# A change to a kernel

A Trainium2 kernel in Tile. Each change is traced through the code before it is run; then its result is given, and at the end why.

## The inputs

From the reference program:

~~~python
D_MODEL = 1024
BATCH = 1
SEQ = 2048
DEPTH = 1
GRID_W = 64
CTX_LEN = 256
D_S5 = D_MODEL // 2
D_CONF = D_MODEL - D_S5
D_MIX = D_S5 + D_CONF
S5_GROUP = 16
S5_GROUPS = D_S5 // S5_GROUP
S5_STATE = 64
CONV_K = 31
FFN_K = 3
D_FF = 2816
N_MOD = 6
EPS = 1e-6
LN_EPS = 1e-5
DT_MIN = 1e-3
DT_MAX = 1e-1
C_STD = 0.5
kernel_name = "hymba_style_s5_conformer_dit_block"
_drawn_inputs = setup_inputs
def setup_inputs(seed: int = 0) -> dict:
    key = jax.random.key(seed)
    ks = jax.random.split(key, 32)
    nrm = jax.random.normal
    G, P = S5_GROUPS, S5_STATE
    lam_im0 = math.pi * jnp.arange(P, dtype=jnp.float32)
    return {
        "x": nrm(ks[0], (BATCH, SEQ, D_MODEL), jnp.float32),
        "c": nrm(ks[1], (BATCH, D_MODEL), jnp.float32),
        "ctx": nrm(ks[2], (BATCH, CTX_LEN, D_MODEL), jnp.float32),
        "c_ctx": nrm(ks[3], (D_MODEL,), jnp.float32),
        "norm1_g": 1.0 + 0.05 * nrm(ks[4], (DEPTH, D_MODEL)),
        "norm2_g": 1.0 + 0.05 * nrm(ks[5], (DEPTH, D_MODEL)),
        "w_mod": 0.5 * D_MODEL ** -0.5 * nrm(ks[6], (DEPTH, D_MODEL, N_MOD * D_MODEL)),
        "b_mod": 0.02 * nrm(ks[7], (DEPTH, N_MOD * D_MODEL)),
        "w_in": D_MODEL ** -0.5 * nrm(ks[8], (DEPTH, D_MODEL, D_S5 + 2 * D_CONF)),
        "s5_lam_re": -0.5 + 0.01 * nrm(ks[9], (DEPTH, 2, G, P)),
        "s5_lam_im": lam_im0 + 0.01 * nrm(ks[10], (DEPTH, 2, G, P)),
        "s5_log_dt": jax.random.uniform(ks[11], (DEPTH, 2, G), minval=math.log(DT_MIN), maxval=math.log(DT_MAX)),
        "s5_b_re": (2 * S5_GROUP) ** -0.5 * nrm(ks[12], (DEPTH, 2, G, P, S5_GROUP)),
        "s5_b_im": (2 * S5_GROUP) ** -0.5 * nrm(ks[13], (DEPTH, 2, G, P, S5_GROUP)),
        "s5_c_re": C_STD * nrm(ks[14], (DEPTH, 2, G, S5_GROUP, P)),
        "s5_c_im": C_STD * nrm(ks[15], (DEPTH, 2, G, S5_GROUP, P)),
        "s5_d": nrm(ks[16], (DEPTH, D_S5)),
        "w_glu": D_S5 ** -0.5 * nrm(ks[17], (DEPTH, D_S5, D_S5)),
        "b_glu": 0.02 * nrm(ks[18], (DEPTH, D_S5)),
        "conf_w": CONV_K ** -0.5 * nrm(ks[19], (DEPTH, CONV_K, D_CONF)),
        "conf_b": 0.02 * nrm(ks[20], (DEPTH, D_CONF)),
        "conf_ln_g": 1.0 + 0.05 * nrm(ks[21], (DEPTH, D_CONF)),
        "conf_ln_b": 0.02 * nrm(ks[22], (DEPTH, D_CONF)),
        "w_out": D_MIX ** -0.5 * nrm(ks[23], (DEPTH, D_MIX, D_MODEL)),
        "ffn_w_up": D_MODEL ** -0.5 * nrm(ks[24], (DEPTH, D_MODEL, 2 * D_FF)),
        "ffn_conv_w": FFN_K ** -0.5 * nrm(ks[25], (DEPTH, FFN_K, D_FF)),
        "ffn_conv_b": 0.02 * nrm(ks[26], (DEPTH, D_FF)),
        "ffn_w_down": D_FF ** -0.5 * nrm(ks[27], (DEPTH, D_FF, D_MODEL)),
        "final_g": 1.0 + 0.05 * nrm(ks[28], (D_MODEL,)),
    }
def setup_inputs(seed=0):
    import zlib
    import numpy as np
    out = dict(_drawn_inputs(seed))
    spreads = {}
    factors = {'ctx': 7.474,
     'c_ctx': 8.0,
     'norm1_g': 6.747,
     'norm2_g': 3.493,
     'b_mod': 2.806,
     's5_lam_re': 8.0,
     'b_glu': 8.0,
     'conf_b': 8.0,
     'conf_ln_g': 7.629,
     'conf_ln_b': 8.0,
     'ffn_conv_b': 8.0}
    for name, (base, spread) in spreads.items():
        noise = np.random.default_rng([zlib.crc32(name.encode()), seed]).standard_normal(out[name].shape)
        drawn = base * np.exp(spread * noise) if base else spread * noise
        out[name] = __import__('jax').numpy.asarray(drawn.astype(out[name].dtype))
    for name, factor in factors.items():
        out[name] = (out[name] * factor).astype(out[name].dtype)
    return out
~~~

## The kernel

This version passes the check below. Parts that the changes do not touch are left out, as marked.

~~~python
from contextlib import ExitStack
import numpy as np
import concourse.bass as bass
import concourse.tile as tile
from concourse import mybir
from concourse._compat import with_exitstack
FT = mybir.dt.float32
FR = mybir.dt.float32r
I32 = mybir.dt.int32
AF = mybir.ActivationFunctionType
OP = mybir.AluOpType
PSUM = bass.MemoryType.PSUM
DRAM = bass.MemoryType.DRAM
D = 1024
KT = 8
NQ = 4
TQ = 512
NG = 32
# ... lines 19 to 21 left out
NL = 128
NC_ = 16
NK = NL + NC_
NKX = NK + NC_
NF = 22
W = 64
CK = 31
# ... lines 29 to 37 stand in the diff
COLS = {}
_o = 0
for _n, _w in (("c2", 16), ("bmod", 48), ("n1", 8), ("n2", 8), ("fg", 8), ("bglu", 4), ("cw", 4 * CK),
               ("cb", 4), ("lg", 4), ("lb", 4), ("fw", NF * 3), ("fb", NF)):
    COLS[_n] = (_o, _w)
    _o += _w
NCOL = _o
@with_exitstack
def tile_block(ctx, tc, xl, cxl, wmod, cols, s5p, dcol, eye, win, wglu, wout, wup, wdn, out):
    nc = tc.nc
# ... lines 48 to 61 stand in the diff
        return pp_["ax"].tile([128, 512], FT, name="ax")
    def ps_fl():
        return pp_["fl"].tile([128, 512], FT, name="fl")
    U_d = dr.tile([NG, 16, 16, NK], FT, name="U_d")
    KC_d = dr.tile([NB, 128, 496], FT, name="KC_d")
    WI_d = dr.tile([2, NB, 128, GB * 256], FT, name="WI_d")
# ... lines 68 to 75 stand in the diff
    SY.dma_start(cl, cols)
    def col(n, i=None):
        o, w = COLS[n]
        return cl[:, o:o + w] if i is None else cl[:, o + i:o + i + 1]
    ident = const.tile([128, 128], FT, name="ident")
# ... lines 81 to 83 left out
    on1k = const.tile([128, 128], FT, name="on1k")
    V.memset(on1k, 1.0 / 1024)
    on512 = const.tile([128, 128], FT, name="on512")
    V.memset(on512, 1.0 / 512)
# ... lines 88 to 112 stand in the diff
    scw = const.tile([128, KT, 32], FT, name="scw")
    V.memset(scw, 0.0)
    A.activation(sc2, col("c2"), AF.Silu)
    V.tensor_copy(scw[:, :, 0:2], sc2.rearrange("p (k v) -> p k v", v=2))
    def mod_block(n, pool, fill=False):
        ps = ps_fl() if fill else ps_ax()
# ... lines 119 to 125 stand in the diff
                j = kt % 4
                TE.matmul(ps[32 * j:32 * j + 32, :], lhsT=scw[:, kt, :], rhs=wr[:, k2, :], start=(kt < 4),
                          stop=(kt >= 4), tile_position=(0, 32 * j), skip_group_check=True)
        mr = pool.tile([128, 512], FT, name="mr", bufs=1)
        A.copy(mr, ps)
        pt = ps_fl() if fill else ps_ax()
        for b in range(4):
            TE.transpose(pt[:, b * 128:b * 128 + 128], mr[:, b * 128:b * 128 + 128], ident)
        src = pt.rearrange("p (b j r) -> p b r j", b=4, j=4)[:, :, 0:2, :]
        m = mod[:, 4 * n:4 * n + 4, :]
        V.tensor_reduce(m, src, axis=mybir.AxisListType.X, op=OP.add)
        V.tensor_tensor(m, m, col("bmod")[:, 4 * n:4 * n + 4].unsqueeze(2).to_broadcast([128, 4, 2]), op=OP.add)
    def scale_rows(i, g, blk, v):
        V.scalar_tensor_tensor(gs[:, i, :], mod[:, blk:blk + 8, v], 1.0, col(g), op0=OP.add, op1=OP.mult)
    def split_w(wr, n=1024, tag="w", bufs=None, eng=None):
        h = wp.tile([128, 1024], FR, name=tag + "H", bufs=bufs)
        l = wp.tile([128, 1024], FR, name=tag + "L", bufs=bufs)
# ... lines 143 to 145 left out
    def load_w(src, tag="w", bufs=None, eng=None):
        wr = wp.tile([128, 1024], FT, name="wr", bufs=4)
        SY.dma_start(wr, src)
        return split_w(wr, 1024, tag, bufs, eng)
    def mm3(ps, wh, wl, xh, xlo, first, last):
        TE.matmul(ps, lhsT=wh, rhs=xh, start=first, stop=False)
        TE.matmul(ps, lhsT=wh, rhs=xlo, start=False, stop=False)
        TE.matmul(ps, lhsT=wl, rhs=xh, start=False, stop=last)
    rt = ExitStack()
    cg = rt.enter_context(tc.tile_pool(name="cg", bufs=2, side="right", reuse_waits="tile"))
    tw = ExitStack()
    tbw = tw.enter_context(tc.tile_pool(name="tbw", bufs=1, side="right", reuse_waits="tile"))
    p1 = ExitStack()
    xr_p = p1.enter_context(tc.tile_pool(name="xr_p", bufs=8, reuse_waits="tile"))
    sm = p1.enter_context(tc.tile_pool(name="sm", bufs=2, reuse_waits="tile"))
    tb = p1.enter_context(tc.tile_pool(name="tb", bufs=1, reuse_waits="tile"))
    def xload(q):
        n, nk = (256, 4) if q is None else (512, 2)
        src = cxl if q is None else xl[q]
        r = []
        for h in range(KT // nk):
            t = xr_p.tile([128, nk, n], FT, name="xr")
# ... lines 168 to 172 left out
        acc = sm.tile([128, nk, n], FT, name="acc", bufs=1)
        A.activation(acc, xs[0], AF.Square)
        for t in xs[1:]:
            sq = sm.tile([128, nk, n], FT, name="sq", bufs=1)
            A.activation(sq, t, AF.Square)
            V.tensor_tensor(acc, acc, sq, op=OP.add)
        ms = ps_ax()
# ... lines 180 to 182 left out
    def xapply(xs, n, rb, gi, shb, v, spill=None):
        nk = KT // len(xs)
        H = xp.tile([128, KT, 512], FR, name="xH")
        L = xp.tile([128, KT, 512], FR, name="xL")
        for i, t in enumerate(xs):
            for k in range(nk):
                kt = i * nk + k
                sh = mod[:, shb + kt, v:v + 1]
# ... lines 191 to 198 left out
            if spill is not None:
                ks = slice(i * nk, (i + 1) * nk)
                A.copy(H[:, ks, :], t)
                V.tensor_tensor(L[:, ks, :], t, H[:, ks, :].bitcast(FT), op=OP.subtract)
                SY.dma_start(X_d[spill, :, ks, :], t)
# ... lines 204 to 227 stand in the diff
    SY.dma_start(sp, s5p[:, :192])
    xc = xload(None)
    for n in (2, 3):
        mod_block(n, sm)
# ... lines 232 to 249 left out
    def ts(o, i, s1, s2, o0, o1=None):
# ... lines 251 to 256 left out
        V.tensor_tensor(o, a, b, op=op)
        return o
    def stt(o, a, s, b, o0, o1):
        V.scalar_tensor_tensor(o, a, s, b, op0=o0, op1=o1)
# ... lines 261 to 280 left out
    n_, r_ = tiny(), tiny()
# ... lines 282 to 289 left out
    A.activation(sh_, r_, AF.Sin, scale=0.5)
# ... lines 291 to 320 left out
        tv = tmp.rearrange("p g c -> p (g c)")[:, :n * 64].rearrange("p (n g) -> p n g", n=n)
# ... lines 322 to 333 left out
    BA = tbw.tile([128, 66, 16], FT, name="BA")
# ... lines 335 to 340 left out
    tt(BA[:, 0:64, :], b1, bc16(qr), OP.mult)
    tt(tmp, b2, bc16(t1), OP.mult)
    tt(BA[:, 0:64, :], BA[:, 0:64, :], tmp, OP.add)
    tt(BB, b2, bc16(t2), OP.mult)
# ... lines 345 to 361 stand in the diff
    tv_ = ExitStack()
    tbv = tv_.enter_context(tc.tile_pool(name="tbv", bufs=1, side="right", reuse_waits="tile"))
    tu_ = ExitStack()
    tbu = tu_.enter_context(tc.tile_pool(name="tbu", bufs=1, side="right", reuse_waits="tile"))
    def win_tab(d, gb, engs):
        g0 = d * 32 + gb * GB
        wt = tbu.tile([128, 1024], FT, name="wt", bufs=1)
        for i, g2 in enumerate((g0, g0 + 2)):
            eng = engs[i]
# ... lines 371 to 391 left out
        ps = ps_fl()
# ... lines 393 to 423 left out
    def s5_pass(x, q):
        H, L = x
# ... lines 426 to 428 left out
        for j in range(4):
            wh, wl = load_w(win[j], eng=P)
            whv = wh.rearrange("p (k m) -> p k m", k=KT)
            wlv = wl.rearrange("p (k m) -> p k m", k=KT)
            u = tb.tile([128, T, 32], FT, name="ut", bufs=2)
            ps = ps_mm()
            for k in range(KT):
# ... lines 436 to 442 stand in the diff
        av = ac.rearrange("p (r w) -> p r w", w=W)
        gv = gt.rearrange("p (r w) -> p r w", w=W)
# ... lines 445 to 451 stand in the diff
            pt = cf.tile([128, 512], FT, name="pt", bufs=2)
            ln = W - abs(d)
            tv = pt[:, :8 * ln].rearrange("p (r w) -> p r w", w=ln)
            A.activation(tv, gv[:, :, max(0, d):W - max(0, -d)], AF.Copy, scale=cw[:, 15 + d:16 + d])
            o = pv[:, :, max(0, -d):W - max(0, d)]
            P.tensor_tensor(o, o, tv, op=OP.add)
        for d in ds[:30 - NP]:
            yield
            o = av[:, :, max(0, -d):W - max(0, d)]
            i = gv[:, :, max(0, d):W - max(0, -d)]
# ... lines 462 to 482 stand in the diff
                wlv = wl.rearrange("p (k m) -> p k m", k=KT)
                ps = ps_mm()
                for k in range(KT):
                    mm3(ps, whv[:, k], wlv[:, k], H[:, k, :], L[:, k, :], k == 0, k == KT - 1)
                pp.append(ps)
# ... lines 488 to 494 stand in the diff
        for _ in range(n):
            t = next(tabs)
            win_tab(t // 8, t % 8, (V, V))
# ... lines 498 to 503 left out
        X[q] = xapply(*x, rb, 0, 0, 0, q if q > 1 else None)
# ... lines 505 to 520 left out
    s5_pass(X[0], 0)
    s5_pass(X[1], 1)
    tu_.close()
# ... lines 524 to 534 stand in the diff
        wi = []
        for d in range(2):
            w_ = s_in.tile([128, GB, 2, 128], FT, name="wi", bufs=WB)
            SY.dma_start(w_.rearrange("p g k m -> p (g k m)"), WI_d[d, gb])
# ... lines 539 to 541 left out
        for i in range(2):
            a = gb * 2 + i
            for d in range(2):
                ps = ps_ax() if d == 0 else pp_["cv"].tile([128, 512], FT, name="cv")
                for ri in range(2):
                    for k in range(2):
                        for b in range(2):
                            sil = TE.matmul(ps[64 * b:64 * b + 64, ri * NK:(ri + 1) * NK],
                                      lhsT=wi[d][:, 2 * i + b, k, ri * 64:(ri + 1) * 64],
                                      rhs=u[:, k, 2 * i + b, :], start=(k == 0), stop=(k == 1),
# ... lines 552 to 561 stand in the diff
    cf = rt.enter_context(tc.tile_pool(name="cf", bufs=2, side="right", reuse_waits="tile"))
    sap = [list(q) for q in S[:, :, :, :, 0].ap]
    def sview(nf, rep=False, four=False):
        base = S[:, :, :, :, nf]
# ... lines 566 to 626 stand in the diff
            for k in range(2):
                TE.matmul(o, lhsT=u[:, k, 2 * i + g, NC_:NK], rhs=M[:, g, k, :], start=(k == 0),
                          stop=False)
            TE.matmul(o, lhsT=h0[:, g, :], rhs=wf[:, 0, g, 16:272], start=False, stop=False)
# ... lines 631 to 634 left out
        if a % 4 == 3:
            yv = yL[:, j % 2].rearrange("p a b -> p (a b)").rearrange("p (t e) -> p t e", t=T)
            yq = yH[:, j % 2].rearrange("p a b -> p (a b)").rearrange("p (h t k) -> p t h k", h=2, t=T)
            for t4 in range(4):
                pt = ps_ax()
                for t in range(4):
                    TE.transpose(pt[:, t * 128:(t + 1) * 128], yv[:, 4 * t4 + t, :], ident)
                A.activation(yq[:, 4 * t4:4 * t4 + 4], pt.rearrange("p (t h k) -> p t h k", t=4, h=2),
# ... lines 643 to 654 stand in the diff
        wr = wp.tile([128, 1024], FT, name="wr", bufs=4)
        SY.dma_start(wr, wglu[:, 2 * h:2 * h + 2, :].rearrange("p k m -> p (k m)"))
        wv = wr.rearrange("p (k m) -> p k m", k=2)
        A.copy(wgH[:, 2 * h:2 * h + 2, :], wv)
        V.tensor_tensor(wgL[:, 2 * h:2 * h + 2, :], wv, wgH[:, 2 * h:2 * h + 2, :].bitcast(FT), op=OP.subtract)
    yqs = {}
    def load_y(half):
        yq = gp.tile([128, 4, T, 64], FT, name="yq")
# ... lines 663 to 692 stand in the diff
        gL = gp.tile([128, 4, TQ], FR, name="gL")
        for j in range(4):
            h4 = gH[:, j, :].rearrange("p (k t) -> p k t", t=T)
# ... lines 696 to 726 stand in the diff
            for k in range(KT):
                mm3(ps, whv[:, k], wlv[:, k], mH[:, k], mL[:, k], k == 0, k == KT - 1)
            xb = lp.tile([128, TQ], FT, name="xb")
            SY.dma_start(xb, xl[q, :, m, :])
            V.scalar_tensor_tensor(xb, ps, mod[:, 16 + m, 0:1], xb, op0=OP.mult, op1=OP.add)
            SY.dma_start(H_d[q, :, m, :], xb)
# ... lines 733 to 846 stand in the diff
    def cols_of(v):
        return v.reshape(-1, 128).T
    x = f["x"][0].reshape(4, 512, 8, 128).transpose(0, 3, 2, 1)
    cx = f["ctx"][0].reshape(256, 8, 128).transpose(2, 1, 0)
    wmod = f["w_mod"][0].reshape(8, 128, 12, 512).transpose(2, 1, 0, 3)
    c2 = np.stack([f["c"][0], f["c_ctx"]], -1).reshape(8, 128, 2).transpose(1, 0, 2).reshape(128, 16)
    parts = dict(c2=c2, bmod=cols_of(f["b_mod"][0]), n1=cols_of(f["norm1_g"][0]), n2=cols_of(f["norm2_g"][0]),
                 fg=cols_of(f["final_g"]), bglu=cols_of(f["b_glu"][0]),
                 cw=f["conf_w"][0].reshape(31, 4, 128).transpose(2, 1, 0).reshape(128, 124),
                 cb=cols_of(f["conf_b"][0]), lg=cols_of(f["conf_ln_g"][0]), lb=cols_of(f["conf_ln_b"][0]),
                 fw=f["ffn_conv_w"][0].reshape(3, 22, 128).transpose(2, 1, 0).reshape(128, 66),
                 fb=cols_of(f["ffn_conv_b"][0]))
# ... lines 859 to 877 left out
def kernel(**inputs):
# ... lines 879 to 882 left out
    for name, a in _lay(inputs).items():
        a = np.ascontiguousarray(a)
        arrays[f"in_{name}"] = a
        args.append(nc.dram_tensor(f"in_{name}", a.shape, mybir.dt.from_np(a.dtype), kind="ExternalInput").ap())
    args.append(nc.dram_tensor("out_0", (4, 128, 8, 512), FT, kind="ExternalOutput").ap())
# ... lines 888 to 892 left out
~~~

## The check

Each version is built for the chip and then run in the instruction-level simulator with its race detector on. The run must end, and the outputs must be finite and agree with the reference within bounds. A version can fail by a data race, a semaphore race, a deadlock, NaN or inf, wrong values, a read of memory that it has not written, or a refusal by the build. The simulator fills memory that was never written with NaN and refuses most reads of bytes that still belong to an earlier tile. Tile gives a tile its slot at its first write; tiles of one tag take their slots in the order in which the code first writes them, while other ready work may be reordered; a deadlock over slots is found when the kernel is built. The race detector takes semaphore waits and drains, with what follows from them, as order. Queue order serves between TensorE's matmuls and transposes, except in the row-tile case below; on another engine it does not order a compute instruction's write after an earlier compute instruction's read, whatever the distance. It also counts as data races, when nothing orders them, two engines on one PSUM bank and 32-partition quadrant, reads included; two matmuls from different row tiles of one tiling mode into one bank and quadrant; and two Pool instructions in which different Q7 cores both read or both write the same 16 partitions, the cores being counted from each operand's start partition. A wait on an engine's compute instruction covers its earlier compute instructions. Most reads of SBUF or PSUM bytes last written under another tensor's name are refused, padding included.

## Change 1, to the kernel above

~~~diff
--- before.py
+++ after.py
@@ -29,9 +29,19 @@
 EPS = 1e-6
 LN_EPS = 1e-5
 NP = 10
-SC0 = 100
-PRE = 0
 UB = 2
+MB = (0, 1, 1, 1)
+MC = (1, 1, 1, 1)
+MD = (1, 0, 0, 0)
+ECS = "VPPPP"
+CG = 20
+CP = 6
+CS = 12
+KA = 14
+PJ = (0,) + (4,) * 9 + (0,) * 4
+KX = 9
+OP_ = 2
+EA = (None, None)
 WB = 4
 WV = (5, 9, 13)
 TB = (2, 5, 5, 4)
@@ -48,14 +58,16 @@
     V, A, P, TE, SY = nc.vector, nc.scalar, nc.gpsimd, nc.tensor, nc.sync
     const = ctx.enter_context(tc.tile_pool(name="const", bufs=1))
     dr = ctx.enter_context(tc.tile_pool(name="dr", bufs=1, space=DRAM))
-    xp = ctx.enter_context(tc.tile_pool(name="xp", bufs=2))
     wp = ctx.enter_context(tc.tile_pool(name="wp", bufs=2))
+    xps = ExitStack()
+    xp = xps.enter_context(tc.tile_pool(name="xp", bufs=2, reuse_waits="tile"))
     pp_ = {}
     pss = ExitStack()
     def psums(**kw):
         for k, v in kw.items():
             pp_[k] = pss.enter_context(tc.tile_pool(name="ps_" + k, bufs=v, space=PSUM, reuse_waits="tile"))
     psums(mm=3, ax=2, fl=1, cv=2)
+    EC = [{"V": V, "P": P}[e] for e in ECS]
     def ps_mm():
         return pp_["mm"].tile([128, 512], FT, name="mm")
     def ps_ax():
@@ -68,8 +80,7 @@
     WA_d = dr.tile([NB, 2, 128, 2, 2 * 272], FT, name="WA_d")
     Y_d = dr.tile([2, 4, 128, T * 64], FT, name="Y_d")
     G_d = dr.tile([NQ, 4, 128, TQ], FT, name="G_d")
-    W_d = dr.tile([NQ, 128, 4, TQ], FT, name="W_d")
-    V_d = dr.tile([NQ, 128, 4, TQ], FT, name="V_d")
+    M_d = dr.tile([NQ, 128, KT, TQ], FT, name="M_d")
     H_d = dr.tile([NQ, 128, KT, TQ], FT, name="H_d")
     X_d = dr.tile([NQ, 128, KT, TQ], FT, name="X_d")
     cl = const.tile([128, NCOL], FT, name="cl")
@@ -88,25 +99,30 @@
     epsc = const.tile([128, 2], FT, name="epsc")
     V.memset(epsc[:, 0:1], EPS)
     V.memset(epsc[:, 1:2], LN_EPS)
-    def rstd_bc(ms, n, pool, eps):
+    def rstd_col(ms, n, pool, eps, tag="vr", ps=ps_ax, st=None):
         nb = n // 128
-        vr = pool.tile([32, 512], FT, name="vr", bufs=1)
+        vr = pool.tile([128, 512], FT, name=tag, bufs=1)[:32]
         A.activation(vr[:, :n], ms[:32, :n], AF.Identity, bias=epsc[:32, eps:eps + 1])
-        pt = ps_ax()
+        pt = ps()
         for b in range(nb):
             TE.transpose(pt[:, b * 32:b * 32 + 32], vr[:, b * 128:b * 128 + 128], ident[:32, :32])
         v = pt[:, :nb * 32].rearrange("p (b r) -> p b r", r=32)[:, :, 0]
-        st = pool.tile([128, 3, 4], FT, name="stt")
+        if st is None:
+            st = pool.tile([128, 3, 4], FT, name="stt")
         r0, t0, sd = st[:, 0, :nb], st[:, 1, :nb], st[:, 2, :nb]
         A.activation(sd, v, AF.Sqrt)
         V.reciprocal(r0, sd)
         V.scalar_tensor_tensor(t0, r0, -0.5, v, op0=OP.mult, op1=OP.mult)
         V.tensor_tensor(t0, t0, r0, op=OP.mult)
         V.scalar_tensor_tensor(r0, t0, 1.5, r0, op0=OP.add, op1=OP.mult)
-        pb = ps_ax()
-        for b in range(nb):
-            TE.transpose(pb[:, b * 128:b * 128 + 128], st[:, 0, b:b + 1].to_broadcast([128, 128]), ident)
+        return r0
+    def bcast(r0, ps=ps_ax):
+        pb = ps()
+        for b in range(r0.shape[-1]):
+            TE.transpose(pb[:, b * 128:b * 128 + 128], r0[:, b:b + 1].to_broadcast([128, 128]), ident)
         return pb
+    def rstd_bc(ms, n, pool, eps, tag="vr", ps=ps_ax):
+        return bcast(rstd_col(ms, n, pool, eps, tag, ps), ps)
     mod = const.tile([128, 48, 2], FT, name="mod")
     gs = const.tile([128, 3, KT], FT, name="gs")
     sc2 = const.tile([128, 16], FT, name="sc2")
@@ -119,7 +135,10 @@
         if not fill:
             big = xp.tile([128, KT, 512], FT, name="xH" if n % 2 == 0 else "xL")
         for h in range(4):
-            wr = pool.tile([128, 2, 512], FT, name="mw", bufs=2) if fill else big[:, 2 * h:2 * h + 2, :]
+            if fill:
+                wr = wp.tile([128, 1024], FT, name="wr", bufs=4).rearrange("p (k n) -> p k n", k=2)
+            else:
+                wr = big[:, 2 * h:2 * h + 2, :]
             SY.dma_start(wr, wmod[n, :, 2 * h:2 * h + 2, :])
             for k2 in range(2):
                 kt = 2 * h + k2
@@ -204,24 +223,18 @@
         return H, L
     def xhat(xs, n, gi, shb, v, spill=None):
         return xapply(xs, n, xstat(xs, n), gi, shb, v, spill)
-    def xhat_again(q, sh=None, eng=None):
+    def split_load(src, eng, H, L):
+        for h in range(4):
+            xr = wp.tile([128, 1024], FT, name="wr", bufs=4).rearrange("p (k n) -> p k n", k=2)
+            SY.dma_start(xr, src[:, 2 * h:2 * h + 2, :])
+            ks = slice(2 * h, 2 * h + 2)
+            A.copy(H[:, ks, :], xr)
+            (eng or V).tensor_tensor(L[:, ks, :], xr, H[:, ks, :].bitcast(FT), op=OP.subtract)
+        return H, L
+    def xhat_again(q, eng=None):
         H = xp.tile([128, KT, 512], FR, name="xH")
         L = xp.tile([128, KT, 512], FR, name="xL")
-        for h in range(4):
-            xr = wp.tile([128, 2, 512], FT, name="wr", bufs=4)
-            SY.dma_start(xr, X_d[q, :, 2 * h:2 * h + 2, :])
-            if sh is None:
-                ks = slice(2 * h, 2 * h + 2)
-                A.copy(H[:, ks, :], xr)
-                (eng or V).tensor_tensor(L[:, ks, :], xr, H[:, ks, :].bitcast(FT), op=OP.subtract)
-            else:
-                for k in range(2):
-                    kt = 2 * h + k
-                    b = mod[:, sh + kt, 0:1]
-                    A.activation(H[:, kt, :], xr[:, k, :], AF.Identity, bias=b)
-                    V.scalar_tensor_tensor(L[:, kt, :], xr[:, k, :], b, H[:, kt, :].bitcast(FT), op0=OP.add,
-                                           op1=OP.subtract)
-        return H, L
+        return split_load(X_d[q], eng, H, L)
     s5 = ExitStack()
     s5r = s5.enter_context(tc.tile_pool(name="s5r", bufs=1, side="right", reuse_waits="tile"))
     sp = s5r.tile([128, 3 * 64], FT, name="sp")
@@ -345,17 +358,23 @@
     tt(tmp, b1, bc16(qi), OP.mult)
     tt(BB, BB, tmp, OP.subtract)
     ts(c1, c1, sg[:, 1:2], None, OP.mult)
-    CF = const.tile([128, 2, 2, 32], FT, name="CF")
-    cfv = CF.rearrange("p t d (r a) -> p t d r a", r=2)
+    CF = const.tile([128, 3, 2, 2, 32], FT, name="CF")
+    cfv = CF.rearrange("p l t d (a r) -> p l t d a r", r=2)
     for b in range(2):
         rows = slice(64 * b, 64 * b + 64)
         vr_ = LR[rows, 16, :].rearrange("p (d a b) -> p d a b", d=2, b=2)[:, :, :, b]
         vi_ = LI[rows, 16, :].rearrange("p (d a b) -> p d a b", d=2, b=2)[:, :, :, b]
-        V.tensor_copy(cfv[rows, 0, :, 0, :], vr_)
-        V.tensor_copy(cfv[rows, 0, :, 1, :], vr_)
-        V.tensor_copy(cfv[rows, 1, :, 0, :], vi_)
-        V.tensor_scalar(cfv[rows, 1, :, 1, :], vi_, -1.0, None, op0=OP.mult)
-    dg = const.tile([16, NG, 16], FT, name="dg")
+        V.tensor_copy(cfv[rows, 0, 0, :, :, 0], vr_)
+        V.tensor_copy(cfv[rows, 0, 0, :, :, 1], vr_)
+        V.tensor_copy(cfv[rows, 0, 1, :, :, 0], vi_)
+        V.tensor_scalar(cfv[rows, 0, 1, :, :, 1], vi_, -1.0, None, op0=OP.mult)
+    for l in range(2):
+        r_, i_, r2, i2 = CF[:, l, 0], CF[:, l, 1], CF[:, l + 1, 0], CF[:, l + 1, 1]
+        V.tensor_tensor(r2, r_, r_, op=OP.mult)
+        V.tensor_tensor(i2, i_, i_, op=OP.mult)
+        V.tensor_tensor(r2, r2, i2, op=OP.subtract)
+        V.scalar_tensor_tensor(i2, r_, 2.0, i_, op0=OP.mult, op1=OP.mult)
+    dg = tbw.tile([16, NG, 16], FT, name="dg")
     V.tensor_tensor(dg, ident[:16, :16].unsqueeze(1).to_broadcast([16, NG, 16]),
                     dc.unsqueeze(2).to_broadcast([16, NG, 16]), op=OP.mult)
     s5.close()
@@ -436,7 +455,7 @@
                 mm3(ps[:, :n], whv[:, k], wlv[:, k], H[:, k, :n], L[:, k, :n], k == 0, k == KT - 1)
             A.copy(u[:, ::-1, :nk], ps[:, :n].rearrange("p (k s) -> p s k", s=T))
             SY.dma_start(U_d[8 * j:8 * j + 8, :, :, o:o + nk].rearrange("g c s k -> (g c) s k"), u[:, :, :nk])
-    def conv_ops(j, q):
+    def conv_ops(j, q, pa):
         gt = cf.tile([128, 512], FT, name="ci", bufs=2)
         SY.dma_start(gt, G_d[q, j])
         ac = pp_["cv"].tile([128, 512], FT, name="cv")
@@ -445,7 +464,6 @@
         cw = col("cw")[:, j * CK:(j + 1) * CK]
         A.activation(ac, gt, AF.Identity, bias=col("cb", j), scale=cw[:, 15:16])
         ds = [d * sgn for d in range(1, 16) for sgn in (1, -1)]
-        pa = cf.tile([128, 512], FT, name="pa", bufs=2)
         pv = pa.rearrange("p (r w) -> p r w", w=W)
         P.memset(pa, 0.0)
         for d in ds[30 - NP:]:
@@ -462,21 +480,49 @@
             V.scalar_tensor_tensor(o, i, cw[:, 15 + d:16 + d], o, op0=OP.mult, op1=OP.add)
         yield
         V.tensor_tensor(pa, ac, pa, op=OP.add)
-        A.dma_start(V_d[q, :, j, :], pa)
     def conv_all():
         for q in range(NQ):
+            a = cf.tile([128, 4, TQ], FT, name="la", bufs=2)
             for j in range(4):
-                for _ in conv_ops(j, q):
+                for _ in conv_ops(j, q, a[:, j, :]):
                     yield q
+            for _ in layer_norm(q, a):
+                yield q
+    def layer_norm(q, a):
+        def col_mean(f):
+            ts_ = cf.tile([128, TQ], FT, name="lsum", bufs=1)
+            P.tensor_tensor(ts_, f(0), f(1), op=OP.add)
+            for j in (2, 3):
+                P.tensor_tensor(ts_, ts_, f(j), op=OP.add)
+            mu = ps_fl()
+            TE.matmul(mu, lhsT=on512, rhs=ts_, start=True, stop=True)
+            return mu
+        def sq(j):
+            t = cf.tile([128, TQ], FT, name="pt", bufs=2)
+            A.activation(t, a[:, j, :], AF.Square)
+            return t
+        mu = col_mean(lambda j: a[:, j, :])
+        yield
+        V.tensor_tensor(a, a, mu.unsqueeze(1).to_broadcast([128, 4, TQ]), op=OP.subtract)
+        rb = rstd_bc(col_mean(sq), TQ, cf, 1, "lsum", ps_fl)
+        yield
+        V.tensor_tensor(a, a, rb.unsqueeze(1).to_broadcast([128, 4, TQ]), op=OP.mult)
+        for j in range(4):
+            A.activation(a[:, j, :], a[:, j, :], AF.Silu, bias=col("lb", j), scale=col("lg", j))
+        SY.dma_start(M_d[q, :, 4:8, :], a)
+    cv_q = [0]
+    def conv_steps(n):
+        with tc.issue_after(last.ins):
+            for _ in range(n):
+                cv_q[0] = next(conv, NQ)
     def conv_upto(q):
-        with tc.issue_after(last.ins):
-            for v in conv:
-                if v > q:
-                    break
-    def conf_block(j, xs, half):
-        wv = load_w(win[4 + j], eng=P if half else V)
-        wg = load_w(win[8 + j], eng=P if half else V)
-        for qi_, (H, L) in enumerate(xs):
+        while cv_q[0] <= q:
+            conv_steps(1)
+    def conf_block(j, qs, eng):
+        wv = load_w(win[4 + j], eng=eng)
+        wg = load_w(win[8 + j], eng=eng)
+        for q in qs:
+            H, L = X[q]
             pp = []
             for wh, wl in (wv, wg):
                 whv = wh.rearrange("p (k m) -> p k m", k=KT)
@@ -488,7 +534,7 @@
             g = cg.tile([128, 512], FT, name="sgm", bufs=2)
             A.activation(g, pp[1], AF.Sigmoid)
             V.tensor_tensor(g, pp[0], g, op=OP.mult)
-            SY.dma_start(G_d[2 * half + qi_, j], g)
+            SY.dma_start(G_d[q, j], g)
     X = {}
     tabs = iter(range(16))
     def tables(n):
@@ -524,11 +570,30 @@
     p1.close()
     p2 = ExitStack()
     sS = p2.enter_context(tc.tile_pool(name="sS", bufs=1, reuse_waits="tile"))
-    S = sS.tile([128, 2, 2, 16, NK], FT, name="S")
+    S = sS.tile([128, 2, 16, 2, NK], FT, name="S")
     st_ = p2.enter_context(tc.tile_pool(name="st_", bufs=2, reuse_waits="tile"))
     def load_u(u, gb):
         for a in range(2):
             SY.dma_start(u[:, a], U_d[4 * gb:4 * gb + 4, 8 * a:8 * a + 8].rearrange("g c s k -> (c s) g k"))
+    def sweep(pool, d, a0, na, lvl, o0, st, m):
+        def at(n):
+            f = n if d == 0 else NK - 1 - n
+            base = S[:, d, a0:a0 + na, :, f]
+            z = [list(q) for q in base.ap]
+            return base, z, [st if d == 0 else -st, m]
+        nx = 2 * na
+        ob, oz, om = at(o0)
+        ib, iz, im = at(o0 - (1 << lvl))
+        src = bass.AP(tensor=ib.tensor, offset=ib.offset, ap=[iz[0], [0, 2], [iz[2][0], nx], im])
+        dst3 = bass.AP(tensor=ob.tensor, offset=ob.offset, ap=[oz[0], [oz[2][0], nx], om])
+        dst4 = bass.AP(tensor=ob.tensor, offset=ob.offset, ap=[oz[0], oz[1], oz[2], om])
+        pt = pool.tile([128, 2, nx, m], FT, name="bp", bufs=1)
+        qt = pool.tile([128, nx, m], FT, name="bq", bufs=1)
+        c = CF[:, lvl, :, d, 2 * a0:2 * a0 + nx].unsqueeze(3).to_broadcast([128, 2, nx, m])
+        V.tensor_tensor(pt, c, src, op=OP.mult)
+        V.tensor_tensor(qt, pt[:, 0], dst3, op=OP.add)
+        sw = pt[:, 1].rearrange("p (a r) m -> p a r m", r=2)[:, :, ::-1, :]
+        V.tensor_tensor(dst4, qt.rearrange("p (a r) m -> p a r m", r=2), sw, op=OP.add)
     st2 = ExitStack()
     s_in = st2.enter_context(tc.tile_pool(name="s_in", bufs=4, reuse_waits="tile"))
     for gb in range(NB):
@@ -552,10 +617,13 @@
                                       tile_position=(0, 64 * b), skip_group_check=True)
                 pv = ps[:, :2 * NK].rearrange("p (r k) -> p r k", r=2)
                 if d == 0:
-                    A.copy(S[:, d, :, a, :], pv)
+                    A.copy(S[:, d, a, :, :], pv)
                 else:
-                    V.tensor_copy(S[:, d, :, a, :NL], pv[:, :, NC_:])
-                    V.tensor_copy(S[:, d, :, a, NL:], pv[:, :, :NC_])
+                    V.tensor_copy(S[:, d, a, :, :NL], pv[:, :, NC_:])
+                    V.tensor_copy(S[:, d, a, :, NL:], pv[:, :, :NC_])
+        for d in range(2):
+            sweep(s_in, d, 2 * gb, 2, 0, 1, 2, 71)
+            sweep(s_in, d, 2 * gb, 2, 1, 3, 4, 35)
     st2.close()
     tv_.close()
     tw.close()
@@ -566,61 +634,58 @@
         stp = sap[1][0] + (NK - 1 - nf) - nf
         dims = [sap[0]] + ([[0, 2]] if rep else []) + [[stp, 2]] + ([sap[2], sap[3]] if four else [[sap[3][0], 32]])
         return bass.AP(tensor=base.tensor, offset=base.offset, ap=dims)
-    steps = []
     scb = ps_ax()
     CFp = scb[:, 0:128].rearrange("p (t d x) -> p t d x", t=2, d=2)
-    V.tensor_copy(CFp, CF)
-    for n in range(1, NK - 1):
-        pt = scb[:, 128 + 128 * (n % 2):256 + 128 * (n % 2)].rearrange("p (t d x) -> p t d x", t=2, d=2)
+    V.tensor_copy(CFp, CF[:, 2])
+    for j in range(1, 35):
+        n = 4 * j + 3
+        pt = scb[:, 128 + 128 * (j % 2):256 + 128 * (j % 2)].rearrange("p (t d x) -> p t d x", t=2, d=2)
         qt = st_.tile([128, 2, 32], FT, name="sc_q")
-        steps.append(V.tensor_tensor(pt, CFp, sview(n - 1, True), op=OP.mult))
+        V.tensor_tensor(pt, CFp, sview(n - 4, True), op=OP.mult)
         V.tensor_tensor(qt, pt[:, 0], sview(n), op=OP.add)
-        sw = pt[:, 1].rearrange("p d (r a) -> p d r a", r=2)[:, :, ::-1, :]
-        last = V.tensor_tensor(sview(n, four=True), qt.rearrange("p d (r a) -> p d r a", r=2), sw, op=OP.add)
-    conf_block(0, [X[0], X[1]], 0)
+        sw = pt[:, 1].rearrange("p d (a r) -> p d a r", r=2)[:, :, :, ::-1]
+        last = V.tensor_tensor(sview(n, four=True), qt.rearrange("p d (a r) -> p d a r", r=2), sw, op=OP.add)
+    mx_ = ExitStack()
+    smx = mx_.enter_context(tc.tile_pool(name="smx", bufs=1, side="right", reuse_waits="tile"))
+    mb = iter(range(4, 12))
+    def mods(n):
+        for _ in range(n):
+            mod_block(next(mb), smx, True)
+    conf_block(0, (0, 1), EC[0])
     with tc.issue_after(sil.ins):
         for j in range(1, 4):
-            conf_block(j, [X[0], X[1]], 0)
+            mods(MB[j])
+            conf_block(j, (0, 1), EC[1])
     conv = conv_all()
-    for _ in range(PRE):
-        next(conv)
-    for n in range(SC0, NK - 2):
-        with tc.issue_after(steps[n].ins):
-            next(conv)
-    X[2] = xhat_again(2, None, P)
-    X[3] = xhat_again(3, None, P)
-    for j in range(4):
-        conf_block(j, [X[2], X[3]], 1)
-    mx_ = ExitStack()
-    smx = mx_.enter_context(tc.tile_pool(name="smx", bufs=1, side="right", reuse_waits="tile"))
-    for n in range(4, 12):
-        mod_block(n, smx, True)
-    scale_rows(2, "n2", 32, 0)
     so = p2.enter_context(tc.tile_pool(name="so", bufs=3, reuse_waits="tile"))
     yH = xp.tile([128, 2, 4, 512], FT, name="xH")
     yL = xp.tile([128, 2, 4, 512], FT, name="xL")
     for a in range(16):
         gb, i = a // 2, a % 2
+        if i == 0:
+            for d in range(2):
+                sweep(so, d, a, 2, 1, 17, 4, 32)
+                sweep(so, d, a, 2, 0, 16, 2, 64)
         wf = so.tile([128, 2, 2, 272], FT, name="wo", bufs=2)
         SY.dma_start(wf.rearrange("p d g e -> p d (g e)"), WA_d[gb, i])
         if i == 0:
             u = so.tile([128, 2, GB, NK], FT, name="u", bufs=2)
             load_u(u, gb)
-        M = so.tile([128, 2, 2, 256], FT, name="M", bufs=3)
+        M = so.tile([128, 2, 2, 256], FT, name="M", bufs=2)
         for g in range(2):
             for k in range(2):
                 o = 32 * (2 * i + g) + 8 * k
                 base = KC_d[gb, o:o + 8, 0:256]
                 ap = [list(z) for z in base.ap]
                 SY.dma_start(M[:, g, k, :], bass.AP(tensor=base.tensor, offset=base.offset, ap=[ap[0], [16, 16], ap[1]]))
-        h0 = so.tile([128, 2, NL], FT, name="hr0")
+        h0 = so.tile([128, 2, NL], FT, name="hr0", bufs=2)
         for ri in range(2):
             for b in range(2):
-                P.tensor_copy(h0[ri * 64:ri * 64 + 64, b, :], S[b * 64:b * 64 + 64, 0, ri, a, NC_ - 1:NC_ - 1 + NL])
-        h1 = so.tile([128, 2, NL], FT, name="hr1")
+                A.copy(h0[ri * 64:ri * 64 + 64, b, :], S[b * 64:b * 64 + 64, 0, a, ri, NC_ - 1:NC_ - 1 + NL])
+        h1 = so.tile([128, 2, NL], FT, name="hr1", bufs=2)
         for ri in range(2):
             for b in range(2):
-                A.copy(h1[ri * 64:ri * 64 + 64, b, :], S[b * 64:b * 64 + 64, 1, ri, a, 1:1 + NL])
+                A.copy(h1[ri * 64:ri * 64 + 64, b, :], S[b * 64:b * 64 + 64, 1, a, ri, 1:1 + NL])
         ps = ps_ax()
         for g in range(2):
             o = ps[:, g * 256:(g + 1) * 256]
@@ -643,12 +708,15 @@
                              AF.Gelu_apprx_tanh)
             for h in range(2):
                 SY.dma_start(Y_d[h, j], yH[:, j % 2].rearrange("p a b -> p (a b)")[:, h * 1024:(h + 1) * 1024])
+    X[2] = xhat_again(2, EC[2])
+    for j in range(4):
+        mods(MC[j])
+        conf_block(j, (2,), EC[3])
     conv_upto(0)
-    mx_.close()
     p2.close()
     p3 = ExitStack()
     gp = p3.enter_context(tc.tile_pool(name="gp", bufs=1, reuse_waits="tile"))
-    lp = p3.enter_context(tc.tile_pool(name="lp", bufs=2, reuse_waits="tile"))
+    X[3] = xhat_again(3)
     wgH = gp.tile([128, 4, 512], FR, name="wgH")
     wgL = gp.tile([128, 4, 512], FR, name="wgL")
     for h in range(2):
@@ -663,30 +731,7 @@
         for j in range(4):
             SY.dma_start(yq[:, j].rearrange("p t k -> p (t k)"), Y_d[half, j])
         yqs[half] = yq
-    def mix_ln(q, mH, mL):
-        a = lp.tile([128, 4, TQ], FT, name="la", bufs=1)
-        SY.dma_start(a, V_d[q])
-        sm_ = lp.tile([128, 2, TQ], FT, name="lsum", bufs=1)
-        P.tensor_tensor(sm_, a[:, 0:2, :], a[:, 2:4, :], op=OP.add)
-        P.tensor_tensor(sm_[:, 0], sm_[:, 0], sm_[:, 1], op=OP.add)
-        mu = ps_ax()
-        TE.matmul(mu, lhsT=on512, rhs=sm_[:, 0], start=True, stop=True)
-        V.tensor_tensor(a, a, mu.unsqueeze(1).to_broadcast([128, 4, TQ]), op=OP.subtract)
-        sq = lp.tile([128, 2, TQ], FT, name="lsq", bufs=1)
-        A.activation(sq, a[:, 2:4, :], AF.Square)
-        sm_ = lp.tile([128, 2, TQ], FT, name="lsum", bufs=1)
-        A.activation(sm_, a[:, 0:2, :], AF.Square)
-        P.tensor_tensor(sm_, sm_, sq, op=OP.add)
-        P.tensor_tensor(sm_[:, 0], sm_[:, 0], sm_[:, 1], op=OP.add)
-        va = ps_ax()
-        TE.matmul(va, lhsT=on512, rhs=sm_[:, 0], start=True, stop=True)
-        rb = rstd_bc(va, TQ, lp, 1)
-        V.tensor_tensor(a, a, rb.unsqueeze(1).to_broadcast([128, 4, TQ]), op=OP.mult)
-        for j in range(4):
-            A.activation(a[:, j, :], a[:, j, :], AF.Silu, bias=col("lb", j), scale=col("lg", j))
-        A.copy(mH[:, 4:8, :], a)
-        V.tensor_tensor(mL[:, 4:8, :], a, mH[:, 4:8, :].bitcast(FT), op=OP.subtract)
-    def mix_glu(q, mH, mL):
+    def mix_glu(q):
         yq = yqs[q // 2]
         yv = yq[:, :, :, 32 * (q % 2):32 * (q % 2) + 32].rearrange("p j t k -> p j k t")
         gH = gp.tile([128, 4, TQ], FR, name="gH")
@@ -696,31 +741,27 @@
             A.copy(h4, yv[:, j])
             V.tensor_tensor(gL[:, j, :].rearrange("p (k t) -> p k t", t=T), yv[:, j], h4.bitcast(FT), op=OP.subtract)
         for m in range(4):
-            ps = ps_ax()
+            ps = ps_mm()
             for k in range(4):
                 mm3(ps, wgH[:, k, m * 128:(m + 1) * 128], wgL[:, k, m * 128:(m + 1) * 128], gH[:, k], gL[:, k],
                     k == 0, k == 3)
-            z = lp.tile([128, TQ], FT, name="gz")
+            if m % 2 == 0:
+                z2 = gp.tile([128, 2, TQ], FT, name="gz", bufs=2)
+            z = z2[:, m % 2, :]
             A.activation(z, ps, AF.Sigmoid, bias=col("bglu", m))
             V.tensor_tensor(z.rearrange("p (k t) -> p k t", t=T), z.rearrange("p (k t) -> p k t", t=T), yv[:, m],
                             op=OP.mult)
-            A.copy(mH[:, m, :], z)
-            V.tensor_tensor(mL[:, m, :], z, mH[:, m, :].bitcast(FT), op=OP.subtract)
-    def norm2(q, acc, pool):
+            if m % 2 == 1:
+                SY.dma_start(M_d[q, :, m - 1:m + 1, :], z2)
+    rs = const.tile([128, NQ, 3, 4], FT, name="rs")
+    def norm2(q, acc):
         ms = ps_ax()
         TE.matmul(ms, lhsT=on1k, rhs=acc, start=True, stop=True)
-        rb = rstd_bc(ms, TQ, pool, 0)
-        for h in range(4):
-            xb = pool.tile([128, 2, TQ], FT, name="xn", bufs=2)
-            SY.dma_start(xb, H_d[q, :, 2 * h:2 * h + 2, :])
-            for k in range(2):
-                m = 2 * h + k
-                V.scalar_tensor_tensor(xb[:, k, :], xb[:, k, :], gs[:, 2, m:m + 1], rb, op0=OP.mult, op1=OP.mult)
-            SY.dma_start(X_d[q, :, 2 * h:2 * h + 2, :], xb)
+        rstd_col(ms, TQ, const, 0, "hacc", st=rs[:, q])
     def out_proj(q, mH, mL):
         acc = const.tile([128, TQ], FT, name="hacc")
         for m in range(KT):
-            wh, wl = load_w(wout[m], eng=P)
+            wh, wl = load_w(wout[m], eng=P if q < OP_ else V)
             whv = wh.rearrange("p (k m) -> p k m", k=KT)
             wlv = wl.rearrange("p (k m) -> p k m", k=KT)
             ps = ps_mm()
@@ -733,114 +774,197 @@
             if m == 0:
                 A.activation(acc, xb, AF.Square)
             else:
-                sq = lp.tile([128, TQ], FT, name="hsq")
+                sq = lp.tile([128, TQ], FT, name="hsq", bufs=1)
                 A.activation(sq, xb, AF.Square)
                 P.tensor_tensor(acc, acc, sq, op=OP.add)
-        return acc
+            if m == KT - 1:
+                norm2(q, acc)
+            yield
     load_y(0)
-    mx = {}
     for q in range(NQ):
-        mx[q] = (xp.tile([128, KT, 512], FR, name="xH"), xp.tile([128, KT, 512], FR, name="xL"))
         if q == 2:
             load_y(1)
-        mix_glu(q, *mx[q])
-        mix_ln(q, *mx[q])
-        if q >= 1:
-            norm2(q - 1, out_proj(q - 1, *mx[q - 1]), lp)
-        conv_upto(q + 1)
-    acc3 = out_proj(3, *mx[3])
+        mix_glu(q)
+        mods(MD[q])
+        conf_block(q, (3,), EC[4])
+        conv_steps(CG)
+    scale_rows(2, "n2", 32, 0)
+    mx_.close()
     p3.close()
+    xps.close()
+    xs = ctx.enter_context(tc.tile_pool(name="xs", bufs=1, reuse_waits="tile"))
+    fp = ctx.enter_context(tc.tile_pool(name="fp", bufs=3, reuse_waits="tile"))
+    lps = ExitStack()
+    lp = lps.enter_context(tc.tile_pool(name="lp", bufs=2, reuse_waits="tile"))
+    pre = [xs.tile([128, KT, 512], FR, name=f"x{n}{t}") for t in "HL" for n in (1, 0)]
+    first = {1: (pre[0], pre[2]), 0: (pre[1], pre[3])}
+    def slot(n):
+        return first.pop(n, None) or [xs.tile([128, KT, 512], FR, name=f"x{n}{t}") for t in "HL"]
+    def take(g, n=4):
+        for _ in range(n):
+            next(g, None)
+    def stage():
+        return fp.tile([128, 2, TQ], FT, name="xr", bufs=2)
+    def mix_load(q, H, L):
+        for h in range(4):
+            xr = stage()
+            SY.dma_start(xr, M_d[q, :, 2 * h:2 * h + 2, :])
+            ks = slice(2 * h, 2 * h + 2)
+            A.copy(H[:, ks, :], xr)
+            V.tensor_tensor(L[:, ks, :], xr, H[:, ks, :].bitcast(FT), op=OP.subtract)
+            yield
+    def proj_all():
+        for q in range(NQ):
+            x = slot(1)
+            conv_upto(q)
+            for _ in mix_load(q, *x):
+                if q:
+                    yield
+            yield from out_proj(q, *x)
+    def xhat2(q, n):
+        xq[q] = H, L = slot(n)
+        rb = fp.tile([128, TQ], FT, name="rb", bufs=1)
+        A.copy(rb, bcast(rs[:, q, 0, :]))
+        for h in range(4):
+            xr = stage()
+            SY.dma_start(xr, H_d[q, :, 2 * h:2 * h + 2, :])
+            for k in range(2):
+                m = 2 * h + k
+                b = mod[:, 24 + m, 0:1]
+                V.scalar_tensor_tensor(xr[:, k, :], xr[:, k, :], gs[:, 2, m:m + 1], rb, op0=OP.mult, op1=OP.mult)
+                A.activation(H[:, m, :], xr[:, k, :], AF.Identity, bias=b)
+                V.scalar_tensor_tensor(L[:, m, :], xr[:, k, :], b, H[:, m, :].bitcast(FT), op0=OP.add,
+                                       op1=OP.subtract)
+            yield
+    dn, hid, xq, hh = {}, {}, {}, {}
+    def up_w(i, e):
+        return load_w(wup[i], eng=e), load_w(wup[NF + i], eng=e)
+    def up_d(i, e):
+        dH = fp.tile([128, 1024], FR, name="dH")
+        dL = fp.tile([128, 1024], FR, name="dL")
+        wr = wp.tile([128, 1024], FT, name="wr", bufs=4)
+        SY.dma_start(wr, wdn[i])
+        A.copy(dH, wr)
+        e.tensor_tensor(dL, wr, dH.bitcast(FT), op=OP.subtract)
+        dn[i] = (dH, dL)
+    def up(i, wv, wg, q):
+        H, L = xq[q]
+        pp = []
+        for wh, wl in (wg, wv):
+            whv = wh.rearrange("p (k m) -> p k m", k=KT)
+            wlv = wl.rearrange("p (k m) -> p k m", k=KT)
+            ps = ps_mm()
+            for k in range(KT):
+                mm3(ps, whv[:, k], wlv[:, k], H[:, k, :], L[:, k, :], k == 0, k == KT - 1)
+            pp.append(ps)
+        pg, pv = pp
+        cw = col("fw")[:, i * 3:i * 3 + 3]
+        t = fp.tile([128, TQ], FT, name="ft", bufs=2)
+        A.activation(t, pg, AF.Identity, bias=col("fb", i), scale=cw[:, 1:2])
+        tv = t.rearrange("p (r w) -> p r w", w=W)
+        pv3 = pg.rearrange("p (r w) -> p r w", w=W)
+        V.scalar_tensor_tensor(tv[:, :, 1:], pv3[:, :, :-1], cw[:, 0:1], tv[:, :, 1:], op0=OP.mult, op1=OP.add)
+        V.scalar_tensor_tensor(tv[:, :, :-1], pv3[:, :, 1:], cw[:, 2:3], tv[:, :, :-1], op0=OP.mult, op1=OP.add)
+        A.activation(t, t, AF.Silu)
+        V.tensor_tensor(t, t, pv, op=OP.mult)
+        hH = fp_[q % 2].tile([128, TQ], FR, name="hH", bufs=3)
+        hL = fp_[q % 2].tile([128, TQ], FR, name="hL", bufs=3)
+        A.copy(hH, t)
+        V.tensor_tensor(hL, t, hH.bitcast(FT), op=OP.subtract)
+        hid[i, q] = (hH, hL)
+    def down(i0, q):
+        for m in range(KT):
+            ps = ps_ax()
+            for n, i in enumerate((i0, i0 + 1)):
+                dH, dL = dn[i]
+                ms = slice(m * 128, (m + 1) * 128)
+                mm3(ps, dH[:, ms], dL[:, ms], *hid[i, q], n == 0, n == 1)
+            h = hh[q][:, m, :]
+            V.scalar_tensor_tensor(h, ps, mod[:, 40 + m, 0:1], h, op0=OP.mult, op1=OP.add)
+    def ffn(i, qs, e=(None, None), dn_=True):
+        ws = up_w(i, e[0])
+        up_d(i, e[1] or V)
+        for q in qs:
+            up(i, *ws, q)
+            if q not in hh:
+                hh[q] = fp_[q % 2].tile([128, KT, TQ], FT, name="hq", bufs=1)
+                SY.dma_start(hh[q], H_d[q])
+        if i % 2 == 1 and dn_:
+            for q in qs:
+                down(i - 1, q)
+    def final(q):
+        ac = fe.tile([128, TQ], FT, name="fac", bufs=1)
+        for m in range(KT):
+            h = hh[q][:, m, :]
+            if m == 0:
+                A.activation(ac, h, AF.Square)
+            else:
+                sq = fe.tile([128, TQ], FT, name="fsq", bufs=2)
+                A.activation(sq, h, AF.Square)
+                V.tensor_tensor(ac, ac, sq, op=OP.add)
+            A.activation(h, h, AF.Copy, scale=col("fg", m))
+        ms = ps_ax()
+        TE.matmul(ms, lhsT=on1k, rhs=ac, start=True, stop=True)
+        rb = rstd_bc(ms, TQ, fe, 0)
+        for n in range(4):
+            for m in (2 * n, 2 * n + 1):
+                h = hh[q][:, m, :]
+                V.tensor_tensor(h, h, rb, op=OP.mult)
+            SY.dma_start(out[q, :, 2 * n:2 * n + 2, :], hh[q][:, 2 * n:2 * n + 2, :])
+    fp_ = {0: fp}
+    conv_upto(0)
+    proj = proj_all()
+    for _ in range(KT):
+        next(proj)
+        conv_steps(CP)
+    take(xhat2(0, 0))
+    xg = None
+    for i in range(KA):
+        conv_steps(CS)
+        ffn(i, (0,), EA)
+        take(proj, PJ[i])
+        if i == KX:
+            conv_upto(NQ - 1)
+            take(proj, 99)
+            xg = xhat2(1, 1)
+        elif xg:
+            take(xg, 1)
+    lps.close()
     rt.close()
     pss.close()
     psums(mm=4, ax=4)
-    fp = ctx.enter_context(tc.tile_pool(name="fp", bufs=2, reuse_waits="tile"))
-    for half in range(2):
-        xs, hh = [xhat_again(2 * half, 24)], []
-        hid = {}
-        def up_w(i):
-            wv = load_w(wup[i])
-            wg = load_w(wup[NF + i])
-            return wv, wg
-        def up_d(i):
-            dH = fp.tile([128, 1024], FR, name="dH", bufs=3)
-            dL = fp.tile([128, 1024], FR, name="dL", bufs=3)
-            wr = wp.tile([128, 1024], FT, name="wr", bufs=4)
-            SY.dma_start(wr, wdn[i])
-            A.copy(dH, wr)
-            V.tensor_tensor(dL, wr, dH.bitcast(FT), op=OP.subtract)
-            hH = fp.tile([128, 1024], FR, name="hH", bufs=3)
-            hL = fp.tile([128, 1024], FR, name="hL", bufs=3)
-            hid[i] = (dH, dL, hH, hL)
-        def up(i, wv, wg, qs):
-            dH, dL, hH, hL = hid[i]
-            for qi_ in qs:
-                H, L = xs[qi_]
-                pp = []
-                for wh, wl in (wg, wv):
-                    whv = wh.rearrange("p (k m) -> p k m", k=KT)
-                    wlv = wl.rearrange("p (k m) -> p k m", k=KT)
-                    ps = ps_mm()
-                    for k in range(KT):
-                        mm3(ps, whv[:, k], wlv[:, k], H[:, k, :], L[:, k, :], k == 0, k == KT - 1)
-                    pp.append(ps)
-                pg, pv = pp
-                cw = col("fw")[:, i * 3:i * 3 + 3]
-                t = fp.tile([128, TQ], FT, name="ft", bufs=2)
-                A.activation(t, pg, AF.Identity, bias=col("fb", i), scale=cw[:, 1:2])
-                tv = t.rearrange("p (r w) -> p r w", w=W)
-                pv3 = pg.rearrange("p (r w) -> p r w", w=W)
-                V.scalar_tensor_tensor(tv[:, :, 1:], pv3[:, :, :-1], cw[:, 0:1], tv[:, :, 1:], op0=OP.mult, op1=OP.add)
-                V.scalar_tensor_tensor(tv[:, :, :-1], pv3[:, :, 1:], cw[:, 2:3], tv[:, :, :-1], op0=OP.mult,
-                                       op1=OP.add)
-                A.activation(t, t, AF.Silu)
-                V.tensor_tensor(t, t, pv, op=OP.mult)
-                sl = slice(qi_ * 512, (qi_ + 1) * 512)
-                A.copy(hH[:, sl], t)
-                V.tensor_tensor(hL[:, sl], t, hH[:, sl].bitcast(FT), op=OP.subtract)
-        def down(i0):
-            for qi_ in range(2):
-                sl = slice(qi_ * 512, (qi_ + 1) * 512)
-                for m in range(KT):
-                    ps = ps_ax()
-                    for n, i in enumerate((i0, i0 + 1)):
-                        dH, dL, hH, hL = hid[i]
-                        ms = slice(m * 128, (m + 1) * 128)
-                        mm3(ps, dH[:, ms], dL[:, ms], hH[:, sl], hL[:, sl], n == 0, n == 1)
-                    h = hh[qi_][:, m, :]
-                    V.scalar_tensor_tensor(h, ps, mod[:, 40 + m, 0:1], h, op0=OP.mult, op1=OP.add)
-        for i in range(NF):
-            ws = up_w(i)
-            up_d(i)
-            up(i, *ws, (0,))
-            if i == 0 and half == 0:
-                norm2(3, acc3, fp)
-            if i == 0:
-                xs.append(xhat_again(2 * half + 1, 24))
-            up(i, *ws, (1,))
-            if i == 0:
-                for q in (2 * half, 2 * half + 1):
-                    hq = fp.tile([128, KT, TQ], FT, name="hq")
-                    SY.dma_start(hq, H_d[q])
-                    hh.append(hq)
-            if i % 2 == 1:
-                down(i - 1)
-        for qi_ in range(2):
-            q = 2 * half + qi_
-            ac = fp.tile([128, TQ], FT, name="fac", bufs=1)
-            A.activation(ac, hh[qi_][:, 0, :], AF.Square)
-            for m in range(1, KT):
-                sq = fp.tile([128, TQ], FT, name="fsq", bufs=2)
-                A.activation(sq, hh[qi_][:, m, :], AF.Square)
-                V.tensor_tensor(ac, ac, sq, op=OP.add)
-            ms = ps_ax()
-            TE.matmul(ms, lhsT=on1k, rhs=ac, start=True, stop=True)
-            rb = rstd_bc(ms, TQ, fp, 0)
-            for h in range(4):
-                o = fp.tile([128, 2, TQ], FT, name="xn", bufs=2)
-                for k in range(2):
-                    m = 2 * h + k
-                    V.scalar_tensor_tensor(o[:, k, :], hh[qi_][:, m, :], col("fg", m), rb, op0=OP.mult, op1=OP.mult)
-                SY.dma_start(out[q, :, 2 * h:2 * h + 2, :], o)
+    fe = ctx.enter_context(tc.tile_pool(name="fe", bufs=2, reuse_waits="tile"))
+    fp_[1] = fe
+    for i in range(KA, NF):
+        ffn(i, (0, 1))
+    final(0)
+    xg = xhat2(2, 0)
+    for i in range(KA - 1):
+        ffn(i, (1,))
+        if KA // 2 <= i:
+            take(xg, 1)
+    take(xg)
+    ffn(KA - 1, (1,), dn_=False)
+    ws = up_w(0, None)
+    up_d(0, V)
+    up(0, *ws, 2)
+    xg = xhat2(3, 1)
+    take(xg)
+    down(KA - 2, 1)
+    final(1)
+    for q in (2, 3):
+        hh[q] = fp_[q % 2].tile([128, KT, TQ], FT, name="hq", bufs=1)
+        SY.dma_start(hh[q], H_d[q])
+    up(0, *ws, 3)
+    for i in range(1, NF - 1):
+        ffn(i, (2, 3))
+    i = NF - 1
+    ws = up_w(i, None)
+    up_d(i, V)
+    for q in (2, 3):
+        up(i, *ws, q)
+        down(i - 1, q)
+        final(q)
     pss.close()
 def _lay(i):
     f = {k: np.asarray(v) for k, v in i.items()}
~~~

### Trace

1. Hunks in order.
 - Constants: interleave counts MB, MC, MD, CG, CP, CS, KA, PJ, KX.
 - `xp` moves to its own stack; `EC` picks V or Pool.
 - `W_d`, `V_d` go; `M_d` comes.
 - `rstd_bc` splits into `rstd_col` and `bcast`.
 - `mod_block` fill and `split_load` stage through `wr`.
 - `CF` gains three levels; `dg` moves to `tbw`.
 - Convolution fills `la`; `layer_norm` runs in the generator, on PSUM tag `fl`.
 - `S` becomes [d, a, r, k]; `sweep` and a stride-4 scan replace the full scan.
 - `conf_block` and mods are redistributed; h0 copies move to ScalarE.
 - GLU output goes to `M_d`; `norm2` keeps only `rs`.
 - The tail becomes generators `proj_all` and `xhat2` and a plain function `ffn`, with pools `xs`, `fp`, `lp`, `fe`.

2. `CF`. Level 0 holds vr in both r slots and +vi, -vi in the imaginary row. The loop forms `r2 = r*r - i*i`, and `i2 = (r*2)*i` keeps the sign pair. Levels 0, 1, 2 are thus the multiplier at index 16 of `LR` and `LI`, its square and its fourth power. All d, a, r and both partition halves are written before the loop reads them.

3. `sweep` addresses. `S[:, d, a0:a0+na, :, f]` has dims partition, [288, 2], [144, 2]; `[iz[2][0], nx]` is [144, 4], which walks (a, r) evenly. Level 0: o0=1, step 2, m=71 gives n=1..141 from 0..140. Level 1: n=3..139 from 1..137. Backward, f=143-n with negative step: n=141 is f=2. Nothing leaves the 144 columns. All operands start at partition 0 with three free dims; `sw` is stored at r reversed, so the real slot gets -vi*im.

4. Does the sparse scan give every state needed? n=4j+3 for j=1..34 is 7..139, from n-4, with `CF[:, 2]`; n=3 is complete already. The late sweeps give n=17,21..141 from 15..139, then even n=16..142 from 15..141. `h0` reads 15..142 and `h1` reads f=1..128, which is n=142..15. n=5, 9 and 13 stay incomplete but are not read. The chain is complete.

5. `sview` under the new layout: `sap[3][0]` is still 144 with count 32, now ordered (a r), matching `CF`'s `(a r)`. The `four` form takes [288,16],[144,2], matching `sw`.

6. PSUM `fl` has one buffer. Can `mu`, held across `yield`, block another user? `mods` calls total 3+4+1=8, for `range(4, 12)`. Seven precede `conv_upto(0)`. The eighth is at q=0 in the GLU loop, when the generator has just taken the first yield of convolution 1 and its earlier layer norm is finished. Within `layer_norm`, `mu` is read before the second `col_mean`, `ms` before `pt`, and `pt` before `pb`. No cycle over that bank appears.

7. `cf` tags. `lsum` is taken by the sum, then by `vr`, whose write needs the matmul that read the sum. `sq(2)` needs a `pt` slot, freed by the Pool add of 0 and 1, already emitted. `cv` belongs only to the generator by then.

8. Does the convolution read `G_d` before it is written? Each q has 4*21+2=86 yields. After `conv_upto(0)`, one step of q=1 is done; four times `conv_steps(20)` make 81. So q=2 and q=3 start after the loop's `conf_block(q, (3,), ...)` has written `G_d[3, 0..3]`. `G_d[2]` was written earlier. `conv_upto(q)` precedes `mix_load(q)`, so `M_d` rows 4..7 are emitted before their read; rows 0..3 come from the GLU loop. Tile tracks these DRAM tiles.

9. `xp` slots, two per tag: X[0], X[1], then yH takes a slot after the (0,1) conf blocks, X[2] the other, X[3] after the Y stores. Every reader is emitted before its successor's writer.

10. Tail, projection. Eight `next(proj)` finish q=0, since q=0 does not yield in `mix_load`; `norm2` runs at m=7 before that yield, so `rs[:, 0]` exists for `xhat2(0, 0)`. PJ gives 9*4=36 trips, exactly 3*(4+8). At i=9 `proj` is finished, then `xg = xhat2(1, 1)` takes i=10..13, four chunks. `x1` passes through projections and then q=1 in code order.

11. Tail, FFN accounting. q=0 runs i=0..13 alone, then 14..21 with q=1; q=1 then runs 0..13, `down(12, 1)` being delayed. At that point dn[12], dn[13] and dn[0] are live, and `dH` has three buffers. hid[12,1] and hid[13,1] sit in `fe`, hid[0,2] in `fp`. hq of 2 follows `final(0)`, hq of 3 follows `final(1)`. The last pair is handled by `down(20, q)` inside the final loop. Each i is summed once for each q.

12. `rb` in `fp` has one buffer; each `xhat2` has emitted its four chunks before the next begins. `stage()` tiles are consumed before each yield. `hacc` goes acc, `vr`, next acc, and rstd's write follows the matmul reading acc.

13. Legality. Pool touches only SBUF, among it weight splits, `la`, `lsum`, `hacc`. VectorE pairs in `layer_norm`, scan and `final` have at most one PSUM input. Every new Pool operand starts at partition 0, and the partition-shifting h0 copies left Pool for ScalarE.

14. Space in the first tail phase, bytes per partition: wp 32768, xs 65536, fp 8192+2048+24576+4096+12288+16384=67584, lp 6144, cg 4096, cf 4096+4096+16384+2048+128=26752, visible const about 8192. Sum 211072, against about 208 KiB: about 1,700 left for const tiles in unprinted lines. `fe` then needs 12288+16384+2048+4096+2048+128=36992, exactly what lp, cg and cf give back. The `so` phase: const 8192, wp 32768, xp 65536, S 36864, st_ 512, so 2048+1024+8704+9216+8192+4096=33280, cg 4096, cf 26752, smx 2048; sum 210048. Both fit on the printed lines; lines 81 to 83 could hold a small const tile, and a 2 KiB one would break it. The `s_in` phase cannot be formed.

15. Pool closes. Right side: `smx` over `cf` over `cg`, closed in that order; `tbw` with `dg` closes after the tables are in DRAM. The readers of `dg` are in unprinted lines. Left side: p3, then xps, then xs, fp, lp; lps closes before `fe` opens. PSUM is re-split only after `conv_upto(NQ - 1)` and projection have ended.

16. Weighing: no fault is established. The riskiest new access is the held `mu` in single-buffered `fl`, closed by the mods all being issued outside a layer norm. The residual doubt is the narrow SBUF total, then the long interleaving. The forecast is that the version passes.

Verdict before the run: it passes the check (chance of passing: 77 in 100).

### Result

The version passed the check.

## Why change 1 passed

A near version produced NaN or inf:

~~~text
NonfiniteError: M_d_84 has 131072 nan elements, 100%
~~~

From that version to this one:

~~~diff
--- before.py
+++ after.py
@@ -817,4 +817,5 @@
         for q in range(NQ):
             x = slot(1)
+            conv_upto(q)
             for _ in mix_load(q, *x):
                 if q:
~~~

The place most open to failure is the read of `M_d` rows 4..7 in `mix_load`. Only `layer_norm`, near the end of the `conv` generator's 4*21+2=86 steps per q, writes those rows. Code order must put that write before the read here; Tile draws no read-after-write dependency on a write emitted later. That rule follows from the code and the message.

Counted from q=1, one step is taken in the `conv_upto(0)` before `p2.close()`, 80 in the GLU loop, 8*6=48 in the first projection and 12 per FFN trip. `proj` starts q=1 at i=1 (153 steps, above 87) and q=2 at i=4 (189, above 173). It starts q=3 at i=7 with 225 steps, but 259 are needed. The later `conv_upto(NQ - 1)` stands at `i == KX`, i=9, too late.

So `conv_upto(q)` in `proj_all` does real work for q=3: it emits the missing 34 steps before `mix_load(3)`.

The near version lacks exactly that line. Its message names `M_d` with 131072 NaN elements, 100%, which is one load of 128*2*512. The likely load is `M_d[3, :, 4:6, :]` at h=2, since the GLU loop had already written rows 0..3. The message names no q.

On a chip. No chip run of this version is shown, and a pass in the simulator leaves that open.

The trace in hindsight. The forecast was right. Step 8 decided it: "`conv_upto(q)` precedes `mix_load(q)`, so `M_d` rows 4..7 are emitted before their read". It counted 86 and 81 correctly but stopped there, so it did not show that q=3 arrives 34 steps short without that line; step 16 named the `mu` bank as riskiest instead.

One clause of step 3 is loose: `dst3`, `qt` and `pt[:, 0]` have two free dims, not three, which changes nothing. The byte sums of step 14 recount to 211072, 36992 and 210048. Step 14 left lines 81 to 83 and the `s_in` phase open, and step 15 left the readers of `dg` open; the pass settles these for the build and the simulator.

To carry over. When a generator that writes a DRAM tile is interleaved by fixed step counts with another that reads it, total the steps emitted before each read, the last block included, and find the line that forces any remainder.
